# A change to a kernel

A Trainium2 kernel in Tile. Each change is traced through the code before it is run; then its result is given, and at the end why.

## The inputs

From the reference program:

~~~python
D_MODEL = 1024
BATCH = 1
SEQ = 256
DEPTH = 2
GRID_W = 64
CTX_LEN = 256
EPS = 1e-6
ROPE_BASE = 10000.0
MLA_HEADS = 8
MLA_NOPE = 64
MLA_ROPE = 32
MLA_V = 64
MLA_Q_RANK = 256
MLA_KV_RANK = 128
Q_BLOCK = 128
RET_HEADS = 4
RET_DK = 64
RET_DV = 128
RET_CHUNK = 128
GLA_HEADS = 4
GLA_DK = 64
GLA_DV = 128
GLA_GATE_RANK = 16
GLA_TAU = 16.0
GLA_CHUNK = 64
N_BRANCH = 3
BRANCH_W = 512
D_FF = 2816
N_EXPERTS = 8
TOP_K = 2
N_DENSE = (DEPTH + 1) // 2
N_MOE = DEPTH // 2
IN_SPLITS = (
    MLA_Q_RANK, MLA_KV_RANK, MLA_ROPE,
    RET_HEADS * RET_DK, RET_HEADS * RET_DK, RET_HEADS * RET_DV, RET_HEADS * RET_DV,
    GLA_HEADS * GLA_DK, GLA_HEADS * GLA_DK, GLA_HEADS * GLA_DV, GLA_HEADS * GLA_DV,
    2 * GLA_GATE_RANK,
    N_BRANCH * D_MODEL,
)
IN_TOTAL = sum(IN_SPLITS)
kernel_name = 'hybrid_mla_retnet_gla_moe_prefix_dit'
~~~

The reference program's inputs, by name, type and shape:

~~~text
x: float32 [1, 256, 1024]
c: float32 [1, 1024]
ctx: float32 [1, 256, 1024]
c_ctx: float32 [1024]
mod_w: float32 [2, 1024, 6144]
mod_b: float32 [2, 6144]
norm1_w: float32 [2, 1024]
norm2_w: float32 [2, 1024]
w_in: float32 [2, 1024, 6592]
mla_q_norm: float32 [2, 256]
mla_w_uq: float32 [2, 256, 768]
mla_kv_norm: float32 [2, 128]
mla_w_ukv: float32 [2, 128, 1024]
ret_decay_logit: float32 [2, 2, 4]
ret_norm_w: float32 [2, 512]
gla_w_gate: float32 [2, 2, 16, 256]
gla_b_gate: float32 [2, 2, 256]
gla_norm_w: float32 [2, 512]
w_branch: float32 [2, 3, 512, 1024]
w_out: float32 [2, 1024, 1024]
ffn_w_gate: float32 [1, 1024, 2816]
ffn_w_up: float32 [1, 1024, 2816]
ffn_w_down: float32 [1, 2816, 1024]
moe_router: float32 [1, 1024, 8]
moe_w_gate: float32 [1, 8, 1024, 2816]
moe_w_up: float32 [1, 8, 1024, 2816]
moe_w_down: float32 [1, 8, 2816, 1024]
final_norm_w: float32 [1024]
~~~

## The kernel

This version passes the check below. Parts that the changes do not touch are left out, as marked.

~~~python
from contextlib import ExitStack
import numpy as np
import concourse.bass as bass
import concourse.tile as tile
from concourse import mybir
F32 = mybir.dt.float32
F32R = mybir.dt.float32r
I32 = mybir.dt.int32
AF = mybir.ActivationFunctionType
OP = mybir.AluOpType
AX = mybir.AxisListType.X
D = 1024
KT = D // 128
CTX = 256
NT = 4
EPS = 1e-6
GRID_W = 64
IN_TOTAL = 6592
C_CQ, C_RQ, C_RK, C_RV, C_RG, C_GQ, C_GK, C_GV, C_GR, C_GZ, C_BG = (
    0, 416, 672, 928, 1440, 1952, 2208, 2464, 2976, 3488, 3520)
FF = 2816
NFT = FF // 128
NE = 8
MLA_SCALE = 96.0 ** -0.5
S1 = ((3, 2, 2), 5, 9)
S2 = ((15, 3, 2), 7, 3)
BIG = 4
AHEAD = 2
def _constants():
# ... lines 30 to 32 left out
    def put(name, a):
        a = np.asarray(a, f).reshape(128, -1)
        off[name] = (sum(c.shape[1] for c in cols), a.shape[1])
        cols.append(a)
    put("ident", np.eye(128))
    def angles(pos, half):
        inv = (f(10000.0) ** (-np.arange(half, dtype=f) / f(half))).astype(f)
        ang = pos.astype(f)[:, None] * inv[None, :]
        return np.cos(ang).astype(f), np.sin(ang).astype(f)
    mc, ms, rc, rs = [], [], [], []
    for t in range(2):
        pos = t * 128 + p
        cr, sr = angles(pos // GRID_W, 8)
        cc, sc = angles(pos % GRID_W, 8)
        mc.append(np.concatenate([cr, cr, cc, cc], 1))
        ms.append(np.concatenate([-sr, sr, -sc, sc], 1))
        c, s = angles(pos, 32)
        rc.append(np.concatenate([c, c], 1))
        rs.append(np.concatenate([-s, s], 1))
    put("sel2", (p[:, None] % 32) == np.arange(2)[None, :])
    put("mcos", np.concatenate(mc, 1))
    put("msin", np.concatenate(ms, 1))
    put("rcos", np.concatenate(rc, 1))
    put("rsin", np.concatenate(rs, 1))
    q = np.arange(256)
    put("dist", np.stack([q[None, :] - (k * 128 + p)[:, None] for k in range(2)], 1))
    s_, i_ = p[:, None], p[None, :]
    blk = i_ // 64
    same = (s_ // 64) == blk
    def rng(lo, hi):
        return ((s_ > lo) & (s_ <= hi)).astype(f)
    c = blk * 64 + 31
    fwd = [rng(-1, i_), rng(i_, 127), rng(c, i_) - rng(i_, c),
           np.where(i_ >= 64, rng(63, i_), rng(i_, 63))]
    def rng2(lo, hi):
        return ((s_ >= lo) & (s_ < hi)).astype(f)
    c = blk * 64 + 32
    bwd = [rng2(i_, 128), rng2(0, i_), rng2(i_, c) - rng2(c, i_),
           np.where(i_ < 64, rng2(i_, 64), rng2(64, i_))]
    put("gm0", np.concatenate(fwd, 1) / 16.0)
    put("gm1", np.concatenate(bwd, 1) / 16.0)
    put("mfb", np.concatenate([np.where(same, (i_ >= s_), 1.0), same & (i_ <= s_)], 1))
    put("upper", s_ < i_)
    put("iota", np.broadcast_to(np.arange(128), (128, 128)))
    put("iota4", np.broadcast_to(128 + np.arange(128) % 32, (128, 128)))
    e = np.arange(8)
    put("place", np.broadcast_to(e, (128, 8)))
    put("tie", np.broadcast_to(7 - np.arange(7), (128, 7)))
    cap = np.full(8, 128)
    cap[BIG] = 160
    put("cap", np.broadcast_to(cap, (128, 8)))
    put("elt", np.broadcast_to((e[None, :] < e[:, None]).reshape(1, 64), (128, 64)))
    return np.ascontiguousarray(np.concatenate(cols, 1)), off
CST, COFF = _constants()
class Kern:
    def __init__(s, tc, A, out, dbg=None):
        s.tc, s.nc, s.A, s.out, s.dbg = tc, tc.nc, A, out, dbg or {}
        s.n = 0
        s.sz = {}
        s.usage = False
        s.nw, s.every = 0, 0
        s.mload = s.mmm = None
    def t(s, pool, shape, dt=F32, tag=None, bufs=None):
        s.n += 1
        b4 = int(np.prod(shape[1:])) * 4
        o = s.sz.get(tag, (0, 0))
        s.sz[tag] = (max(b4, o[0]), max(bufs or 1, o[1]))
        kw = {} if bufs is None else {"bufs": bufs}
        return pool.tile(list(shape), dt, name=f"{tag}_{s.n}", tag=tag, **kw)
    def ps(s, tag):
        return s.t(s.pp, [128, 512], F32, tag, s.psb[tag])
    def dump(s, name, ap):
        if name in s.dbg:
            s.nc.sync.dma_start(s.dbg[name], ap)
    def cst(s, name, shape=None):
        return s.cm[name]
    def consts(s, pool, names):
        o0 = COFF[names[0]][0]
        o1 = sum(COFF[names[-1]])
        c = s.t(pool, [128, o1 - o0], F32, "c_" + names[0], 1)
        s.nc.gpsimd.dma_start(c, s.A["cst"][:, o0:o1])
        for n in names:
            o, w = COFF[n]
            s.cm[n] = c[:, o - o0:o - o0 + w]
    def region(s, name):
        return s.tc.tile_pool(name=f"{name}{s.n}", bufs=1, reuse_waits="tile")
    def load(s, out, in_):
        s.last = s.nc.sync.dma_start(out, in_).ins
    def copy(s, eng, out, in_):
        if eng == "a":
            s.nc.scalar.copy(out, in_)
        else:
            s.nc.vector.tensor_copy(out, in_)
    def split(s, hi, lo, src):
        s.nc.scalar.copy(hi, src)
        s.nc.vector.tensor_tensor(lo, src, hi.bitcast(F32), OP.subtract)
    def weight(s, src, scale=None, raws=None):
        a, b = src.shape[1], src.shape[2]
        hi = s.t(s.ring, [128, a, b], F32R, "wh", s.rb[1])
        lo = s.t(s.ring, [128, a, b], F32R, "wl", s.rb[2])
        st = (a + 1) // 2
        for k in range(0, a, st):
            n = min(st, a - k)
            raw = s.t(s.ring, [128, n, b], F32, "raw", s.rb[0])
            s.load(raw, src[:, k:k + n])
            if raws is not None:
                raws += [raw[:, j] for j in range(n)]
            if scale is None:
                s.split(hi[:, k:k + n], lo[:, k:k + n], raw)
            else:
                for j in range(n):
                    f = scale[:, k + j:k + j + 1]
                    s.nc.scalar.mul(hi[:, k + j], raw[:, j], f)
                    s.nc.vector.scalar_tensor_tensor(lo[:, k + j], raw[:, j], f, hi[:, k + j].bitcast(F32),
                                                     OP.mult, OP.subtract)
        return hi, lo
    def mm3(s, ps, l, r, first, last):
        m = s.nc.tensor.matmul
        m(ps, l[0], r[0], start=first, stop=False)
        m(ps, l[0], r[1], start=False, stop=False)
        m(ps, l[1], r[0], start=False, stop=last)
    def mmw(s, ps, items, first, last, wleft):
        m = s.nc.tensor.matmul
        ops = []
        for l, r in items:
            ops.append((l[0], r[0]))
            ops.append((l[0], r[1]) if wleft else (l[1], r[0]))
        for l, r in items:
            ops.append((l[1], r[0]) if wleft else (l[0], r[1]))
        for i, (l, r) in enumerate(ops):
            m(ps, l, r, start=first and i == 0, stop=last and i == len(ops) - 1)
    def rsqrt(s, out, v, n):
        s.nc.vector.tensor_scalar(v, v, EPS, None, OP.add)
        s.nc.gpsimd.tensor_tensor(out, v, s.mhalf[:, :n], OP.pow)
    def small(s, n, tag="sm"):
        return s.t(s.cp, [128, n], F32, f"{tag}{n}", 6)
    def start(s):
        nc, A = s.nc, s.A
        cp = s.cp
        s.cm = {}
        s.consts(cp, ["ident", "sel2"])
        s.ident = s.cst("ident")
        s.vrow = {}
        s.nrow = 0
        s.vcol = cp.tile([128, 128], F32, name="vcol")
        s.vectors(nc.scalar, ("c", "c_ctx"))
        th = cp.tile([128, 16], F32, name="th")
        nc.scalar.activation(th, s.vcol[:, 0:16], AF.Tanh, scale=0.5)
        nc.vector.scalar_tensor_tensor(th, th, 1.0, s.vcol[:, 0:16], OP.add, OP.mult)
        s.cond = cp.tile([128, KT, 32], F32, name="cond")
        nc.vector.memset(s.cond, 0.0)
        nc.vector.tensor_scalar(s.cond[:, :, 0:2], th.rearrange("p (s k) -> p k s", s=2), 0.5, None, OP.mult)
        s.mhalf = cp.tile([128, 8], F32, name="mhalf")
        nc.gpsimd.memset(s.mhalf, -0.5)
        s.one = cp.tile([128, 1], F32, name="one")
        nc.gpsimd.memset(s.one, 1.0)
        s.vectors(nc.scalar, ("norm1_w", "norm2_w"))
    def vectors(s, q, names):
        nc = s.nc
        rows = s.t(s.sb, [128, 128], F32, "t2", s.nt2)
        r0 = s.nrow
        for name in names:
            a = s.A[name]
            n = int(np.prod(a.shape)) // 128
            if len(a.shape) == 2:
                a = a.rearrange("l (r p) -> (l r) p", p=128)
            else:
                a = a.rearrange("(r p) -> r p", p=128)
            q.dma_start(rows[s.nrow - r0:s.nrow - r0 + n, :], a)
            s.vrow[name] = (s.nrow, n)
            s.nrow += n
        n = s.nrow - r0
        ps = s.ps("tr")
        nc.tensor.transpose(ps[:, :n], rows[:n], s.ident[:n, :n])
        nc.vector.tensor_copy(s.vcol[:, r0:r0 + n], ps[:, :n])
    def head_norms(s):
        s.vectors(s.nc.gpsimd, ("mla_q_norm", "mla_kv_norm", "ret_norm_w", "gla_norm_w"))
        s.hn = s.cp.tile([128, 16], F32, name="hn")
        r0 = s.vrow["ret_norm_w"][0]
        s.nc.vector.tensor_scalar(s.hn, s.vcol[:, r0:r0 + 16], 0.5, None, OP.mult)
    def vc(s, name, l, per):
        r = s.vrow[name][0] + l * per
        return s.vcol[:, r:r + per]
    def mod_start(s):
        nc = s.nc
        rows = s.t(s.sb, [96, 128], F32, "t2", s.nt2)
        nc.scalar.dma_start(rows, s.A["mod_b"].rearrange("l (r p) -> (l r) p", p=128))
        ps = s.ps("tr")
        nc.tensor.transpose(ps[:, :96], rows, s.ident[:96, :96])
        s.bcol = s.cp.tile([128, 2, 48], F32, name="bcol")
        nc.vector.tensor_copy(s.bcol, ps[:, :96].rearrange("p (l r) -> p l r", l=2))
        s.modc = [s.cp.tile([128, 48, 2], F32, name=f"modc{l}") for l in range(2)]
        s.mods = [(l, c) for l in range(2) for c in range(48) if (l, c) >= (0, 16)]
    def mod_load(s, raw, l, c, n):
        s.load(raw, s.A["mod_w"][l].rearrange("(k p) c -> p k c", p=128)[:, :, c * 128:(c + n) * 128])
        return l, c, n, raw
    def mod_mm(s, l, c, n, raw):
        nc = s.nc
        ps = s.ps("mm")
        w = n * 128
        for k in range(KT):
            j = 32 * (k % 4)
            nc.tensor.matmul(ps[j:j + 32, :w], s.cond[:, k, :], raw[:, k, :], start=(k < 4), stop=(k >= 4))
        part = s.t(s.sb, [128, 512], F32, "t2", s.nt2)
        nc.scalar.copy(part[:, :w], ps[:, :w])
        return l, c, n, part
    def mod_fin(s, l, c, n, part):
        nc = s.nc
        pt = s.ps("mm")
        for b in range(n):
            nc.tensor.matmul(pt[:, 2 * b:2 * b + 2], part[:, b * 128:(b + 1) * 128], s.cst("sel2"),
                             start=True, stop=True)
        nc.vector.tensor_tensor(s.modc[l][:, c:c + n, :], pt[:, :2 * n].rearrange("p (b s) -> p b s", b=n),
                                s.bcol[:, l, c:c + n].unsqueeze(2).to_broadcast([128, n, 2]), OP.add)
    def mod_acc(s, l, c, n, raw):
        v = s.nc.vector
        acc = s.t(s.sb, [128, 2, 128], F32, "mpart", 1)
        for st in range(2):
            v.tensor_scalar(acc[:, st], raw[:, 0], s.cond[:, 0, st:st + 1], None, OP.mult)
            for k in range(1, KT):
                v.scalar_tensor_tensor(acc[:, st], raw[:, k], s.cond[:, k, st:st + 1], acc[:, st], OP.mult, OP.add)
        return l, c, n, acc
    def mod_col(s, l, c, n, acc):
        nc = s.nc
        pt = s.ps("mm")
        for st in range(2):
            nc.tensor.matmul(pt[:, st:st + 1], acc[:, st], s.one, start=True, stop=True)
        nc.vector.tensor_scalar(s.modc[l][:, c], pt[:, 0:2], s.bcol[:, l, c:c + 1], None, OP.add)
    def tick(s):
        s.nw += 1
        if s.every and s.nw % s.every == 0:
            s.trickle()
    def trickle(s):
        ld, mm = s.mload, s.mmm
        s.mload = s.mmm = None
        if mm:
            s.mod_col(*mm)
        if ld:
            s.mmm = s.mod_acc(*ld)
        if s.mods:
            l, c = s.mods.pop(0)
            s.mload = s.mod_load(s.t(s.sb, [128, KT, 128], F32, "mraw", 1), l, c, 1)
    def mod_until(s, l, c):
        while any(x < (l, c) for x in [m[:2] for m in (s.mmm, s.mload) if m] + s.mods[:1]):
            s.trickle()
    def mod_scale(s, l, part, w, out=None, k0=0, k1=KT):
        out = s.t(s.cp, [128, KT, 2], F32, "cola", 2) if out is None else out
        n = k1 - k0
        s.nc.vector.scalar_tensor_tensor(out[:, k0:k1], s.modc[l][:, part * 8 + k0:part * 8 + k1], 1.0,
                                         w[:, k0:k1].unsqueeze(2).to_broadcast([128, n, 2]), OP.add, OP.mult)
        return out
    def mod_shift(s, l, part):
        return s.modc[l][:, part * 8:part * 8 + 8]
    def mod_rows(s, l, part, k, f=1.0, pool=None):
        nc = s.nc
        g = s.t(pool or s.rg, [128, 1024], F32, f"grow{k}", 1)
        for j in range(2):
            ps = s.ps("sc")
            for b in range(4):
                i = part * 8 + j * 4 + b
                nc.tensor.matmul(ps[:, b * 128:(b + 1) * 128], s.modc[l][:, i, k:k + 1].to_broadcast([128, 128]),
                                 s.ident, start=True, stop=True)
            nc.scalar.mul(g[:, j * 512:(j + 1) * 512], ps, f)
        return g
    def norm_xn(s, x, out):
        nc = s.nc
        v, r = s.small(1), s.small(1)
        nc.scalar.activation(out, x, AF.Square, scale=1.0 / 32.0, accum_out=v)
        s.rsqrt(r, v, 1)
        nc.vector.tensor_scalar(out, x, r, None, OP.mult)
        return r
    def norm_u(s, xn, tiles, a, b):
        u = s.u_tiles()
        for st in (1, 0):
            if (0 if st else 2) in tiles:
                for k in range(0, KT, 2):
                    s.u_part(u, xn, a, b, st, k)
        return u
    def u_tiles(s):
        return s.t(s.sb, [128, KT, 512], F32R, "uh", 1), s.t(s.sb, [128, KT, 512], F32R, "ul", 1)
    def u_part(s, u, xn, a, b, st, k0):
        nc = s.nc
        t0 = 0 if st else 2
        c = slice(t0 * 128, t0 * 128 + 256)
        ps = s.ps("tr")
        uf = s.t(s.sb, [128, 512], F32, "t2", s.nt2)
        for j in range(2):
            k, o = k0 + j, j * 256
            for t in range(2):
# ... lines 322 to 329 left out
        s.split(u[0][:, k0:k0 + 2, c], u[1][:, k0:k0 + 2, c], uf.rearrange("p (k c) -> p k c", k=2))
    def nat(s, chunks, n, act, tiles, evac, tag="mm"):
        kk = sum(c[3] for c in chunks)
        for t in tiles:
            ps = s.ps(tag)
            i = 0
            sl = slice(t * 128, (t + 1) * 128)
            for hi, lo, k0, nk in chunks:
                s.mmw(ps[:, :n], [((act[0][:, k0 + k, sl], act[1][:, k0 + k, sl]), (hi[:, k, :n], lo[:, k, :n]))
                                  for k in range(nk)], i == 0, i + nk == kk, False)
                i += nk
            evac(t, ps)
            s.tick()
    def tra(s, chunks, m0, M, act, c0, c1, ps=None):
        ps = s.ps("mm") if ps is None else ps
        kk = sum(c[3] for c in chunks)
        i = 0
        for hi, lo, k0, nk in chunks:
            s.mmw(ps[:M, c0:c1], [((hi[:, k, m0:m0 + M], lo[:, k, m0:m0 + M]),
                                   (act[0][:, k0 + k, c0:c1], act[1][:, k0 + k, c0:c1])) for k in range(nk)],
                  i == 0, i + nk == kk, True)
            i += nk
        s.tick()
        return ps
    def wcols(s, w, c0, n, scale=None, raws=None):
        K = w.shape[0] // 128
        v = w.rearrange("(k p) c -> p k c", p=128)
        step = min(K, max(1, 2048 // n))
        out = []
        for k0 in range(0, K, step):
            nk = min(step, K - k0)
            hi, lo = s.weight(v[:, k0:k0 + nk, c0:c0 + n], None if scale is None else scale[:, k0:k0 + nk], raws)
            out.append((hi, lo, k0, nk))
        return out
    def rope(s, x, nh, w, half, cos, sin):
        nc = s.nc
        g = w // (2 * half)
        a = s.t(s.sb, [128, 512], F32, "t2", s.nt2)[:, :nh * w].rearrange("p (h w) -> p h w", h=nh)
        b = s.t(s.sb, [128, 512], F32, "t2", s.nt2)[:, :nh * w].rearrange("p (h w) -> p h w", h=nh)
        cb = cos.unsqueeze(1).to_broadcast([128, nh, w])
        nc.vector.tensor_tensor(a, x, cb, OP.mult)
# ... lines 371 to 377 left out
    def s8(s, dt=F32, shape=(128, 4, 512)):
        return s.t(s.sb, shape, dt, "s8", s.ns8)
    def mla_in(s, l, u, TQ):
        nc, A = s.nc, s.A
# ... lines 382 to 385 left out
        def evac(t, ps):
            qq = t in TQ
            v, r = s.small(2), s.small(2)
            j = s.t(s.sb, [128, 512], F32, "t2", s.nt2)
            if qq:
                nc.scalar.activation(j[:, :256], ps[:, 0:256], AF.Square, scale=1.0 / 16.0, accum_out=v[:, 0:1])
# ... lines 392 to 394 left out
            s.rsqrt(r[:, lo:2], v[:, lo:2], 2 - lo)
            cn = s.t(s.sb, [128, 512], F32, "t2", s.nt2)
            if qq:
                nc.vector.tensor_scalar(cn[:, 0:256], ps[:, 0:256], r[:, 0:1], None, OP.mult)
            nc.vector.tensor_scalar(cn[:, 256:384], ps[:, 256:384], r[:, 1:2], None, OP.mult)
            kr = s.t(s.sb, [128, 1, 32], F32, "kr", NT)
            s.kr[t] = kr
            nc.scalar.copy(kr[:, 0], ps[:, 384:416])
# ... lines 403 to 413 left out
    def mla_up(s, l, TQ):
# ... lines 415 to 421 left out
        for t in range(NT):
            sl = slice(t * 128, (t + 1) * 128)
            if t in TQ:
                qn = s.t(s.rg, [128, 8, 96], F32, "qn", 2)
                for h0, nh in ((0, 5), (5, 3)):
                    ps = s.ps("mm")
                    n = nh * 96
                    i = 0
# ... lines 430 to 447 left out
            cs = (s.cqh[:, 2, sl], s.cql[:, 2, sl])
            ps = s.ps("mm")
            s.mm3(ps, cs, (hv[:, :, 0:64], lv[:, :, 0:64]), True, True)
            s.copy("v", kn[:, :, 0:64], ps.rearrange("p (h d) -> p h d", d=64))
            nc.gpsimd.tensor_copy(kn[:, :, 64:96], s.kr[t].to_broadcast([128, 8, 32]))
            ps = s.ps("mm")
            s.mm3(ps, cs, (hv[:, :, 64:128], lv[:, :, 64:128]), True, True)
            s.copy("a", vv[:, t], ps)
# ... lines 456 to 498 left out
    def silu_gate(s, l, c, o, u, TQ):
        nc = s.nc
        def evac(t, ps):
            th = s.t(s.sb, [128, 512], F32, "th", 4)
            nc.scalar.activation(th, ps, AF.Tanh, scale=0.5)
            nc.vector.scalar_tensor_tensor(th, th, 1.0, ps, OP.add, OP.mult)
            nc.vector.tensor_tensor(o[:, t], o[:, t], th, OP.mult)
        s.nat(s.wcols(s.A["w_in"][l], c, 512), 512, u, TQ, evac)
    def ret_in(s, l, u, TQ):
        nc, A = s.nc, s.A
        qkT = s.s8()
        def evac(t, ps):
            lo = 0 if t in TQ else 256
            x = s.t(s.sb, [128, 512], F32, "t2", s.nt2)
            s.copy("a", x[:, lo:], ps[:, lo:])
            if t >= 2:
                s.rope(x.rearrange("p (h d) -> p h d", d=64), 8, 64, 32,
                       s.cst("rcos")[:, (t - 2) * 64:(t - 1) * 64], s.cst("rsin")[:, (t - 2) * 64:(t - 1) * 64])
            pt = s.ps("tr")
            b0 = lo // 128
            for b in range(b0, 4):
                nc.tensor.transpose(pt[:, b * 128:(b + 1) * 128], x[:, b * 128:(b + 1) * 128], s.ident)
            s.copy("v", qkT[:, b0:, t * 128:(t + 1) * 128], pt[:, lo:].rearrange("p (b q) -> p b q", q=128))
        ch = s.wcols(A["w_in"][l], C_RQ, 512)
        for t in range(NT):
            lo = 0 if t in TQ else 256
            ps = s.ps("mm")
            i = 0
            for hi, lw, k0, nk in ch:
                for k in range(nk):
                    sl = slice(t * 128, (t + 1) * 128)
                    s.mm3(ps[:, lo:], (u[0][:, k0 + k, sl], u[1][:, k0 + k, sl]),
                          (hi[:, k, lo:], lw[:, k, lo:]), i == 0, i == KT - 1)
                    i += 1
            evac(t, ps)
            s.tick()
        return qkT
    def ret_decay(s):
        nc = s.nc
        x = s.cp.tile([128, 16], F32, name="rdl")
        src = s.A["ret_decay_logit"].rearrange("l d h -> (l d h)").unsqueeze(0).to_broadcast([128, 16])
        nc.gpsimd.dma_start(x, src)
        e = s.cp.tile([128, 16], F32, name="rde")
        nc.scalar.activation(e, x, AF.Abs)
        nc.scalar.activation(e, e, AF.Exp, scale=-1.0)
        nc.scalar.activation(e, e, AF.Ln, bias=1.0)
        s.lg = s.cp.tile([128, 16], F32, name="rlg")
        nc.vector.scalar_tensor_tensor(s.lg, x, 0.0, e, OP.min, OP.subtract)
        s.lgn = s.cp.tile([128, 16], F32, name="rlgn")
        nc.vector.tensor_scalar(s.lgn, s.lg, -1.0, None, OP.mult)
        s.lg256 = s.cp.tile([128, 16], F32, name="rl256")
        nc.vector.tensor_scalar(s.lg256, s.lg, 256.0, None, OP.mult)
    def ret_head_D(s, l, h):
# ... lines 552 to 555 left out
        D1 = s.t(s.rg, [128, 512], F32, "D", 3)
        tmp = s.t(s.sb, [128, 512], F32, "t2", s.nt2)
        nc.vector.tensor_scalar(tmp, d, 0.0, s.lg[:, f:f + 1], OP.max, OP.mult)
        nc.vector.tensor_scalar(D0, d, 0.0, s.lgn[:, b:b + 1], OP.min, OP.mult)
        nc.vector.tensor_tensor(D0, D0, tmp, OP.add)
        nc.scalar.activation(D0, D0, AF.Exp)
        nc.vector.scalar_tensor_tensor(D0, d, 0.0, D0, OP.is_equal, OP.add)
        t2 = s.t(s.sb, [128, 512], F32, "t2", s.nt2)
        nc.scalar.activation(D1, d, AF.Exp, bias=s.lg256[:, f:f + 1], scale=s.lg[:, f:f + 1])
        nc.scalar.activation(t2, d, AF.Exp, bias=s.lg256[:, b:b + 1], scale=s.lgn[:, b:b + 1])
        nc.gpsimd.tensor_tensor(D1, D1, t2, OP.add)
        return D0, D1
    def ret_core(s, l, qkT, rv, out, need_ctx):
        nc = s.nc
        T0 = 0 if need_ctx else 2
        for h in range(4):
# ... lines 572 to 577 left out
            for kts, q0, Dm, o in blocks:
                ps = s.ps("sc")
                for j, kt in enumerate(kts):
                    nc.tensor.matmul(ps[:, j * 256:(j + 1) * 256], kk[:, kt * 128:(kt + 1) * 128],
                                     qq[:, q0:q0 + 256], start=True, stop=True)
                nc.vector.scalar_tensor_tensor(Am[:, o:o + 2].rearrange("p a b -> p (a b)"), ps, 0.125, Dm,
                                               OP.mult, OP.mult)
            O = s.ps("sc")
            for t in range(T0, NT):
                srcs = [(0, 0), (1, 1)] if t < 2 else [(2, 0), (3, 1), (4, 2), (5, 3)]
                q0 = (t % 2) * 128
                for i, (a, kt) in enumerate(srcs):
                    nc.tensor.matmul(O[:, t * 128:(t + 1) * 128], Am[:, a, q0:q0 + 128],
                                     rv[:, kt, h * 128:(h + 1) * 128], start=(i == 0), stop=(i == len(srcs) - 1))
            n = NT - T0
            st, mv, r = s.t(s.sb, [128, 4, 6], F32, "bst", 2), s.t(s.sb, [128, 4, 2], F32, "bmv", 2), s.small(4)
            for t in range(T0, NT):
                nc.vector.bn_stats(st[:, t], O[:, t * 128:(t + 1) * 128])
                nc.vector.bn_aggr(mv[:, t], st[:, t])
            var = s.small(4)
            nc.vector.tensor_scalar(var[:, T0:], mv[:, T0:, 1], EPS, None, OP.add)
            nc.gpsimd.tensor_tensor(r[:, T0:], var[:, T0:], s.mhalf[:, :n], OP.pow)
            for t in range(T0, NT):
                sl = slice(t * 128, (t + 1) * 128)
                nc.vector.tensor_scalar(out[:, t, h * 128:(h + 1) * 128], O[:, sl], mv[:, t, 0:1], r[:, t:t + 1],
                                        OP.subtract, OP.mult)
    def yT(s, y, tiles):
        nc = s.nc
        yh = s.s8(F32R)
        yl = s.s8(F32R)
        for t in tiles:
            pt = s.ps("tr")
            for b in range(4):
                nc.tensor.transpose(pt[:, b * 128:(b + 1) * 128], y[:, t, b * 128:(b + 1) * 128], s.ident)
            sl = slice(t * 128, (t + 1) * 128)
            s.split(yh[:, :, sl], yl[:, :, sl], pt.rearrange("p (b q) -> p b q", q=128))
        return yh, yl
    def gla_in(s, l, u, TQ):
# ... lines 616 to 618 left out
        gz, wg = gzw[:, 0], gzw[:, 1]
        nc.gpsimd.memset(gz[32:33], 1.0)
        nc.gpsimd.memset(wg, 0.0)
        for d in range(2):
            nc.gpsimd.dma_start(wg[16 * d:16 * d + 16, 256 * d:256 * d + 256], A["gla_w_gate"][l, d])
        nc.gpsimd.dma_start(wg[32:33, :], A["gla_b_gate"][l].rearrange("d c -> (d c)").unsqueeze(0))
        ps = s.tra(s.wcols(A["w_in"][l], C_GZ, 32), 0, 32, u, 0, 512)
        s.copy("a", gz[0:32], ps[0:32])
        la, e = s.s8(), s.s8()
        for t in range(NT):
            ps = s.ps("mm")
            nc.tensor.matmul(ps, gz[:, t * 128:(t + 1) * 128], wg, start=True, stop=True)
            nc.scalar.activation(e[:, t], ps, AF.Abs)
# ... lines 632 to 647 left out
    def gla_states(s):
        S = []
        for d in range(2):
            S.append([])
            for p in range(2):
                S[d].append([])
                for v in range(2):
                    x = s.t(s.rg, [128, 256], F32, f"S{d}{p}{v}", 1)
                    s.nc.gpsimd.memset(x, 0.0)
                    S[d][p].append(x)
        return S
    def gla_core(s, la, gqk, gv, out, need_ctx):
        nc = s.nc
        S = s.gla_states()
# ... lines 662 to 665 left out
        def prep(t, d, q_on):
            r = []
            buf = s.s8(F32, (128, 2, 5, 128))
            for p in range(2):
# ... lines 670 to 676 left out
                q, k = gqk[:, p, sl], gqk[:, 2 + p, sl]
                dec = s.t(s.sb, [128, 1], F32, "gdec", 8)
                e = 127 if d == 0 else 0
                nc.gpsimd.tensor_copy(dec, ex[:, 0, e:e + 1])
                kk = buf[:, p, 0:2]
                qq = off = None
                if q_on:
# ... lines 684 to 688 left out
                    a, b = (slice(64, 128), slice(0, 64)) if d == 0 else (slice(0, 64), slice(64, 128))
                    nc.gpsimd.tensor_tensor(off[:, a], q[:, a], ex[:, 3, a], OP.mult)
                    nc.gpsimd.tensor_tensor(off[:, b], k[:, b], ex[:, 3, b], OP.mult)
                else:
                    nc.vector.tensor_tensor(kk[:, 0], k, ex[:, 1], OP.mult)
                r.append((qq, kk, off, dec))
            pre[t, d] = r
        def update(t, d):
# ... lines 697 to 718 left out
        def state(d):
            return None if seen[d] == 0 else [S[d][p][seen[d] % 2] for p in range(2)]
        def output(t, sts):
            am = s.t(s.rg, [128, 4, 128], F32, "gA", 1)
            v4 = lambda x: x.rearrange("p (h q) -> p h q", h=4)
            for g in range(2):
                X = s.ps("sc")
                pb = 64 * g
                for p in range(2):
# ... lines 728 to 735 left out
                    nc.tensor.matmul(X[64:128, o:o + 64], of[:, 64:128], of[:, 0:64], start=True, stop=True)
                ab = s.t(s.sb, [128, 512], F32, "t2", s.nt2).rearrange("p (h q) -> p h q", h=2)
                nc.vector.tensor_tensor(ab, X.rearrange("p (h q) -> p h q", h=2),
                                        s.cst("mfb").unsqueeze(1).to_broadcast([128, 2, 256]), OP.mult)
                nc.gpsimd.tensor_tensor(am[:, g::2], ab[:, :, 0:128], ab[:, :, 128:256], OP.add)
            O = s.ps("sc")
            for p in range(2):
# ... lines 743 to 749 left out
                for h in (2 * p, 2 * p + 1):
                    nc.tensor.matmul(O[:, h * 128:(h + 1) * 128], am[:, h], gv[:, t, h * 128:(h + 1) * 128],
                                     start=False, stop=True, skip_group_check=True)
            sq = s.t(s.sb, [128, 512], F32, "t2", s.nt2)
            nc.scalar.activation(sq, O, AF.Square, scale=128.0 ** -0.5)
            v, r = s.small(4), s.small(4)
# ... lines 756 to 784 left out
    def gates(s, l, i, half, u, c0):
        ths = []
        wg = s.wcols(s.A["w_in"][l], C_BG + i * 1024 + half * 512, 512)
        for m in range(4):
            ps = s.tra(wg, m * 128, 128, u, c0, 512)
            th = s.t(s.sb, [128, 512], F32, "th", 4)
            s.nc.scalar.activation(th[:, c0:], ps[:, c0:], AF.Tanh, scale=0.5)
            ths.append(th)
        return ths
    def branch(s, l, i, y, u, z, c0, scale, first, ths):
        nc, A = s.nc, s.A
        for half in range(2):
# ... lines 797 to 799 left out
            for m in range(4):
                th = ths[m]
                ps = s.tra(wb, m * 128, 128, y, c0, 512)
                zz = z[half][:, m, c0:]
                if first:
                    nc.vector.scalar_tensor_tensor(zz, th[:, c0:], 1.0, ps[:, c0:], OP.add, OP.mult)
                else:
                    nc.vector.scalar_tensor_tensor(th[:, c0:], th[:, c0:], 1.0, ps[:, c0:], OP.add, OP.mult)
                    nc.vector.tensor_tensor(zz, zz, th[:, c0:], OP.add)
    def zsplit(s, z, c0):
        zh, zl = [], []
        for half in range(2):
            h, lo = s.s8(F32R), s.s8(F32R)
            for m in range(4):
                s.split(h[:, m, c0:], lo[:, m, c0:], z[half][:, m, c0:])
            zh.append(h)
            zl.append(lo)
        return zh, zl
    def gated_add(s, x, ps, g):
        tmp = s.t(s.sb, [128, 512], F32, "t2", s.nt2)
        s.nc.vector.tensor_tensor(tmp, ps, g, OP.mult)
        s.nc.vector.tensor_tensor(x, x, tmp, OP.add)
    def out_proj(s, l, z, x, g, tiles):
        A = s.A
        zh, zl = z
        for half in range(2):
            w = s.wcols(A["w_out"][l], half * 512, 512)
            for t in tiles:
                sl = slice(t * 128, (t + 1) * 128)
                ps = s.ps("mm")
                for k in range(KT):
                    hi, lo, k0, nk = w[k // 4]
                    s.mm3(ps, (zh[k // 4][:, k % 4, sl], zl[k // 4][:, k % 4, sl]),
                          (hi[:, k - k0], lo[:, k - k0]), k == 0, k == KT - 1)
                s.gated_add(x[t][:, half * 512:(half + 1) * 512], ps,
                            g[0 if t >= 2 else 1][:, half * 512:(half + 1) * 512])
                s.tick()
    def ffn(s, v, x, g):
# ... lines 838 to 840 left out
        for f0, nf in [(0, 2)] + [(f, 4) for f in range(2, NFT, 4)]:
            hh, hl = s.s8(F32R), s.s8(F32R)
            for m in range(nf):
                if m % 2 == 0:
                    G = s.wcols(wg, (f0 + m) * 128, 256)
                    U = s.wcols(wu, (f0 + m) * 128, 256)
# ... lines 847 to 851 left out
                else:
                    pg = s.tra(G, o, 128, v, 0, 512)
                    pu = s.tra(U, o, 128, v, 0, 512)
                h = s.t(s.sb, [128, 512], F32, "t2", s.nt2)
                nc.scalar.activation(h, pg, AF.Silu)
                nc.vector.tensor_tensor(h, h, pu, OP.mult)
                s.split(hh[:, m], hl[:, m], h)
            W = [s.weight(dv[:, f0:f0 + nf, half * 512:(half + 1) * 512]) for half in range(2)]
# ... lines 860 to 863 left out
            for t, half in order:
                sl, cs = slice(t * 128, (t + 1) * 128), slice(half * 512, (half + 1) * 512)
                hi, lo = W[half]
                ps = s.ps("mm")
                for k in range(nf):
                    s.mm3(ps, (hh[:, k, sl], hl[:, k, sl]), (hi[:, k], lo[:, k]), k == 0, k == nf - 1)
                s.gated_add(x[t][:, cs], ps, g[0 if t >= 2 else 1][:, cs])
    def route(s, xn, x_tiles, a, b):
        nc, A = s.nc, s.A
        rw = s.rw
        lt = s.ps("sc")
        ub = s.s8(F32, (128, KT, 256))
        for k in range(KT):
            if k % 2 == 0:
                ps = s.ps("tr")
# ... lines 879 to 884 left out
            else:
                nc.scalar.activation(u, ps[:, o:o + 256], AF.Identity, bias=b[:, k, 0:1], scale=a[:, k, 0:1])
        for k in range(KT):
            nc.tensor.matmul(lt[:NE, :256], rw[:, k], ub[:, k], start=(k == 0), stop=(k == KT - 1))
        lts = s.t(s.rg, [NE, 256], F32, "lts", 1)
        nc.scalar.copy(lts, lt[:NE, :256])
# ... lines 891 to 893 left out
        L = s.t(s.rg, [128, 2, NE], F32, "lg", 1)
# ... lines 895 to 930 left out
    def order(s):
        nc = s.nc
        V, N = s.V, NE - 1
        W = s.W = s.t(s.hp, [128, 6, NE], F32, "W", 1)
# ... lines 935 to 953 left out
    def background(s):
        if s.bg:
            try:
                next(s.bg[0])
            except StopIteration:
                s.bg.pop(0)
    def finish(s):
        while s.bg:
            s.background()
    def onehots(s, iota, pos, gate, name):
        nc = s.nc
        OH, OHT = [], s.t(s.rg, [128, 256], F32R, name + "t", 2)
        gs = s.t(s.rg, [128, 1], F32, name + "g", 3)
        for i in range(2):
            oh = s.t(s.rg, [128, 128], F32R, name, 2)
            nc.vector.tensor_scalar(oh, iota, pos[:, i], None, OP.is_equal)
            OH.append(oh)
        yield OH, OHT, gs
        pt = s.ps("tr").bitcast(F32R)
# ... lines 973 to 980 left out
    def dispatch(s, st, pos, gate, extra):
        nc = s.nc
        st["extra"] = extra
        xh, xl = s.xs
        one = s.onehots(s.cst("iota"), pos, gate, "oh")
        OH, st["oht"], st["gs"] = next(one)
        if extra:
            one2 = s.onehots(s.cst("iota4"), pos, gate, "oi")
            OH2, st["oht2"], st["gs2"] = next(one2)
            u2 = st["u2"] = s.t(s.rg, [128, KT, 32], F32, "u2", 1)
            st["acc"] = s.s8(F32, (128, 2, 512))
        eu = s.s8(F32R, (128, 2, KT, 128))
        uh, ul = st["u"] = eu[:, 0], eu[:, 1]
        yield
        next(one)
        yield
        if extra:
            next(one2)
            yield
        for half in range(2):
            for oh, n in [(OH, 128)] + ([(OH2, 32)] if extra else []):
                ps = s.ps("sc")
                for i in range(2):
                    for x in (xh, xl):
                        nc.tensor.matmul(ps[:n], oh[i][:, :n], x[i][:, half * 512:(half + 1) * 512],
                                         start=(i == 0 and x is xh), stop=(i == 1 and x is xl))
                xg = s.t(s.sb, [128, 512], F32, "t2", s.nt2)
                nc.scalar.copy(xg[:n], ps[:n])
                yield
# ... lines 1010 to 1012 left out
                if n == 128:
                    uf = s.t(s.sb, [128, 512], F32, "t2", s.nt2).rearrange("p (q c) -> p q c", q=4)
                for q in range(4):
                    k = half * 4 + q
# ... lines 1017 to 1021 left out
    def moe_weights(s, n, expert):
        prev = None
        def down(wd, f0):
            for half in range(2):
                yield wd[:, f0:min(f0 + 4, NFT), half * 512:(half + 1) * 512]
        for p in range(n):
# ... lines 1028 to 1031 left out
            for f0 in range(0, NFT, 4):
                for m in range(2):
                    for k0 in range(0, KT, 4):
                        yield w[m][:, k0:k0 + 4, f0 * 128:min(f0 + 4, NFT) * 128]
                if prev:
# ... lines 1037 to 1039 left out
    def ahead(s, raws):
        while len(s.wq) <= AHEAD:
            src = next(s.wgen, None)
            if src is None:
                break
            r = []
            s.wq.append((s.weight(src, None, r), r))
        w, r = s.wq.pop(0)
        if raws is not None:
            raws += r
        return w
    def gate_up(s, st, f0):
# ... lines 1052 to 1056 left out
        for w in range(2):
            raws = [] if st["extra"] else None
            ps = s.ps("mm")
            for k0 in range(0, KT, 4):
                hi, lo = s.ahead(raws)
                s.mmw(ps[:, :n], [((u[0][:, k0 + k], u[1][:, k0 + k]), (hi[:, k, :n], lo[:, k, :n]))
                                  for k in range(4)], k0 == 0, k0 + 4 == KT, False)
            pss.append(ps)
            s.background()
            if raws:
                ps = s.ps("mm")
                for k in range(KT):
                    for m in range(nf):
                        nc.tensor.matmul(ps[32 * m:32 * m + 32, :128], st["u2"][:, k], raws[k][:, m * 128:(m + 1) * 128],
                                         start=(k == 0), stop=(k == KT - 1))
                x = s.t(s.rg, [128, 128], F32, "g2", 2)
                v = 32 * nf
                if ext:
                    nc.vector.tensor_tensor(x[:v], ext[0][:v], ps[:v, :128], OP.mult)
                else:
                    nc.scalar.activation(x[:v], ps[:v, :128], AF.Silu)
                ext.append(x)
        if ext:
            pt = s.ps("tr")
            nc.tensor.transpose(pt[:, :v], ext[1][:v], s.ident[:v, :v])
            h2 = s.t(s.rg, [128, 4, 32], F32, "h2", 2)
            nc.vector.tensor_copy(h2[:, :nf].rearrange("p m c -> p (m c)"), pt[:, :v])
        th = s.t(s.sb, [128, 512], F32, "t2", s.nt2)
        h = s.t(s.sb, [128, 512], F32, "t2", s.nt2)
        nc.scalar.activation(th[:, :n], pss[0][:, :n], AF.Silu)
        nc.vector.tensor_tensor(h[:, :n], th[:, :n], pss[1][:, :n], OP.mult)
        return st, f0, nf, h, h2 if ext else None
    def hidden(s, st, f0, nf, h, h2):
        nc = s.nc
        pt = s.ps("tr")
        for m in range(nf):
            nc.tensor.transpose(pt[:, m * 128:(m + 1) * 128], h[:, m * 128:(m + 1) * 128], s.ident)
        hb = s.t(s.rg, [128, 2, 4, 128], F32R, "hh", 3)
        hh, hl = hb[:, 0], hb[:, 1]
        s.split(hh[:, :nf], hl[:, :nf], pt[:, :nf * 128].rearrange("p (m c) -> p m c", c=128))
        return st, f0, nf, hh, hl, h2
    def down(s, st, f0, nf, hh, hl, h2):
# ... lines 1099 to 1101 left out
        for half in range(2):
# ... lines 1103 to 1107 left out
            if raws:
                ps = s.ps("mm")
                for k in range(nf):
                    nc.tensor.matmul(ps[32 * k:32 * k + 32, :], h2[:, k], raws[k], start=True, stop=True)
                a = st["acc"][:32 * nf, half]
                if f0 == 0:
                    nc.vector.tensor_copy(a, ps[:32 * nf])
                else:
                    nc.vector.tensor_tensor(a, a, ps[:32 * nf], OP.add)
        if f0 + nf == NFT:
# ... lines 1118 to 1123 left out
            if st["extra"]:
                a = st["acc"].rearrange("p a b -> p (a b)")
                nc.vector.tensor_scalar(a, a, st["gs2"], None, OP.mult)
    def combine(s, st, first):
        nc = s.nc
        yh, yl = st["y"]
        for i in range(2):
            sl = slice(i * 128, (i + 1) * 128)
            for half in range(2):
                ps = s.ps("mm")
                nc.tensor.matmul(ps, st["oht"][:, sl], yh[:, half], start=True, stop=False)
                nc.tensor.matmul(ps, st["oht"][:, sl], yl[:, half], start=False, stop=not st["extra"])
                if st["extra"]:
                    nc.tensor.matmul(ps, st["oht2"][:, sl].bitcast(F32), st["acc"][:, half], start=False, stop=True)
                av = s.acc[i][:, half * 512:(half + 1) * 512]
                if first:
                    nc.scalar.copy(av, ps)
# ... lines 1141 to 1179 left out
    def run(s, stop=None):
        tc, nc, A = s.tc, s.nc, s.A
        es = ExitStack()
        s.cp = es.enter_context(tc.tile_pool(name="const", bufs=1))
        s.pp = es.enter_context(tc.tile_pool(name="ps", bufs=1, space=bass.MemoryType.PSUM))
        s.psb = {"mm": 3, "tr": 2, "sc": 3}
        s.es = es
        with es:
            s.phase1()
            s.phase2()
    def pools(s, name, rb, nt2, ns8):
        es = ExitStack()
        s.sb = es.enter_context(s.tc.tile_pool(name="sb" + name, bufs=1, reuse_waits="tile"))
        s.ring = es.enter_context(s.tc.tile_pool(name="ring" + name, bufs=1, reuse_waits="tile"))
        s.rb, s.nt2, s.ns8 = rb, nt2, ns8
        return es
    def phase1(s):
        nc, A = s.nc, s.A
        with s.pools("1", *S1):
# ... lines 1199 to 1203 left out
            sh, w = s.mod_shift(0, 0), s.vc("norm1_w", 0, 8)
            a = s.t(s.cp, [128, KT, 2], F32, "cola", 2)
            pend = []
            for c in range(0, KT + 4, 2):
                if c < KT:
                    new = [s.mod_mm(*s.mod_load(s.s8(F32, (128, KT, 256)), 0, p + c, 2)) for p in (0, 8)]
                if 2 <= c <= KT:
                    for x in pend:
                        s.mod_fin(*x)
# ... lines 1213 to 1217 left out
            s.head_norms()
            s.every = 2
            with s.tc.issue_after(s.last):
                s.consts(s.cp, ["rcos", "rsin"])
                z = s.layer(0, u, list(range(NT)))
            s.xp = s.es.enter_context(s.tc.tile_pool(name="xres", bufs=1, side="right", reuse_waits="tile"))
            with s.region("ffn") as s.rg:
                with s.tc.issue_after(s.last):
                    x = s.load_x(s.xp)
                s.mod_until(0, 24)
                if s.usage: print("nw", s.nw, len(s.mods))
                g = [s.mod_rows(0, 2, k, 0.5) for k in range(2)]
                s.out_proj(0, z, x, g, list(range(NT)))
# ... lines 1231 to 1245 left out
            with s.region("out") as s.rg:
# ... lines 1247 to 1252 left out
                s.mb = s.mod_shift(1, 3)
        s.x, s.every = x, 0
    def phase2(s):
        nc, A = s.nc, s.A
        x = s.x
        with s.region("hold") as s.hp:
            s.consts(s.hp, ["upper", "iota", "iota4", "place", "tie", "cap", "elt"])
            s.ones = s.t(s.hp, [128, 128], F32, "ones", 1)
            nc.gpsimd.memset(s.ones, 1.0)
            s.identr = s.t(s.hp, [128, 128], F32R, "identr", 1)
            nc.vector.tensor_copy(s.identr, s.ident)
            s.rw = s.t(s.hp, [128, KT, NE], F32, "rw", 1)
            nc.gpsimd.dma_start(s.rw, A["moe_router"][0].rearrange("(k p) e -> p k e", p=128))
            g = s.mod_rows(1, 5, 0, pool=s.hp)
            s.moe(x)
            with s.pools("4", (1, 1, 1), 2, 2), s.region("fin") as s.rg:
                for i in range(2):
                    nc.vector.tensor_tensor(s.acc[i], s.acc[i], g, OP.mult)
                    nc.vector.tensor_tensor(x[2 + i], x[2 + i], s.acc[i], OP.add)
                fw = s.t(s.rg, [128, 1024], F32, "fw", 1)
                nc.gpsimd.dma_start(fw, A["final_norm_w"].unsqueeze(0).to_broadcast([128, 1024]))
                o = s.norm_all(x, (2, 3))
                for i in range(2):
# ... lines 1276 to 1279 left out
    def load_ctx(s, x):
        xt = s.s8(F32, (128, 2, 1024))
        s.load(xt, s.A["ctx"][0].rearrange("(t p) c -> p t c", p=128))
        x[0], x[1] = xt[:, 0], xt[:, 1]
    def load_x(s, pool=None):
        x = {}
        s.load_ctx(x)
        xt = s.s8(F32, (128, 2, 1024)) if pool is None else s.t(pool, [128, 2, 1024], F32, "xres", 1)
        s.load(xt, s.A["x"][0].rearrange("(t p) c -> p t c", p=128))
        x[2], x[3] = xt[:, 0], xt[:, 1]
        return x
    def norm_all(s, x, tiles):
        xn = {}
        for t in tiles:
            if t % 2 == 0:
                xt = s.s8(F32, (128, 2, 1024))
            xn[t] = xt[:, t % 2]
            s.norm_xn(x[t], xn[t])
        return xn
    def moe(s, x):
        nc = s.nc
        xx = s.t(s.hp, [128, 2, 2, 1024], F32R, "xsplit", 1)
        s.xs = xh, xl = [xx[:, 0, 0], xx[:, 0, 1]], [xx[:, 1, 0], xx[:, 1, 1]]
        at = s.t(s.hp, [128, 2, 1024], F32, "acc", 1)
        s.acc = [at[:, 0], at[:, 1]]
        with s.pools("2", *S2), s.region("moe") as s.rg:
# ... lines 1306 to 1310 left out
            def start(p):
                st = {}
                W, c = (s.V, NE - 1) if p == 0 else (s.W, p)
                s.bg.append(s.dispatch(st, W[:, 2:4, c:c + 1], W[:, 0:2, c:c + 1], p == BIG))
                return st
# ... lines 1316 to 1336 left out
        W = s.W
# ... lines 1338 to 1347 left out
        def value(i, hi, why):
            return nc.values_load(ci[0:1, i, 0:1], min_val=0, max_val=hi, skip_runtime_bounds_check_because=why)
# ... lines 1350 to 1370 left out
_INS = ['x', 'c', 'ctx', 'c_ctx', 'mod_w', 'mod_b', 'norm1_w', 'norm2_w', 'w_in', 'mla_q_norm', 'mla_w_uq',
# ... lines 1372 to 1374 left out
def kernel(**inputs):
# ... lines 1376 to 1379 left out
    for name in _INS + ["cst"]:
# ... lines 1381 to 1384 left out
        A[name] = nc.dram_tensor(f"in_{name}_dram", a.shape, mybir.dt.from_np(a.dtype), kind="ExternalInput").ap()
    out = nc.dram_tensor("out_0_dram", (1, 256, 1024), F32, kind="ExternalOutput").ap()
# ... lines 1387 to 1391 left out
~~~

## The check

Each version is built for the chip and then run in the instruction-level simulator with its race detector on. The run must end, and the outputs must be finite and agree with the reference within bounds. A version can fail by a data race, a semaphore race, a deadlock, NaN or inf, wrong values, a read of memory that it has not written, or a refusal by the build. The simulator fills memory that was never written with NaN and refuses most reads of bytes that still belong to an earlier tile. Tile gives a tile its slot at its first write; tiles of one tag take their slots in the order in which the code first writes them, while other ready work may be reordered; a deadlock over slots is found when the kernel is built.

## Change 1, to the kernel above

~~~diff
--- before.py
+++ after.py
@@ -90,7 +90,7 @@
         s.n = 0
         s.sz = {}
         s.usage = False
-        s.nw, s.every = 0, 0
+        s.nw, s.every, s.macc = 0, 0, []
         s.mload = s.mmm = None
     def t(s, pool, shape, dt=F32, tag=None, bufs=None):
         s.n += 1
@@ -179,9 +179,11 @@
         th = cp.tile([128, 16], F32, name="th")
         nc.scalar.activation(th, s.vcol[:, 0:16], AF.Tanh, scale=0.5)
         nc.vector.scalar_tensor_tensor(th, th, 1.0, s.vcol[:, 0:16], OP.add, OP.mult)
-        s.cond = cp.tile([128, KT, 32], F32, name="cond")
-        nc.vector.memset(s.cond, 0.0)
-        nc.vector.tensor_scalar(s.cond[:, :, 0:2], th.rearrange("p (s k) -> p k s", s=2), 0.5, None, OP.mult)
+        s.cond = cp.tile([128, KT, 2], F32, name="cond")
+        s.cond32 = s.t(s.sb, [128, KT, 32], F32, "th", 4)
+        nc.vector.memset(s.cond32, 0.0)
+        nc.vector.tensor_scalar(s.cond, th.rearrange("p (s k) -> p k s", s=2), 0.5, None, OP.mult)
+        nc.vector.tensor_copy(s.cond32[:, :, 0:2], s.cond)
         s.mhalf = cp.tile([128, 8], F32, name="mhalf")
         nc.gpsimd.memset(s.mhalf, -0.5)
         s.one = cp.tile([128, 1], F32, name="one")
@@ -232,7 +234,7 @@
         w = n * 128
         for k in range(KT):
             j = 32 * (k % 4)
-            nc.tensor.matmul(ps[j:j + 32, :w], s.cond[:, k, :], raw[:, k, :], start=(k < 4), stop=(k >= 4))
+            nc.tensor.matmul(ps[j:j + 32, :w], s.cond32[:, k, :], raw[:, k, :], start=(k < 4), stop=(k >= 4))
         part = s.t(s.sb, [128, 512], F32, "t2", s.nt2)
         nc.scalar.copy(part[:, :w], ps[:, :w])
         return l, c, n, part
@@ -246,18 +248,21 @@
                                 s.bcol[:, l, c:c + n].unsqueeze(2).to_broadcast([128, n, 2]), OP.add)
     def mod_acc(s, l, c, n, raw):
         v = s.nc.vector
-        acc = s.t(s.sb, [128, 2, 128], F32, "mpart", 1)
-        for st in range(2):
+        acc = s.t(s.sb, [128, 2, 128], F32, "mpart", 2)
+        for st in range(1 if (l, c) >= (1, 16) else 2):
             v.tensor_scalar(acc[:, st], raw[:, 0], s.cond[:, 0, st:st + 1], None, OP.mult)
             for k in range(1, KT):
                 v.scalar_tensor_tensor(acc[:, st], raw[:, k], s.cond[:, k, st:st + 1], acc[:, st], OP.mult, OP.add)
         return l, c, n, acc
-    def mod_col(s, l, c, n, acc):
+    def mod_col(s, items):
         nc = s.nc
         pt = s.ps("mm")
-        for st in range(2):
-            nc.tensor.matmul(pt[:, st:st + 1], acc[:, st], s.one, start=True, stop=True)
-        nc.vector.tensor_scalar(s.modc[l][:, c], pt[:, 0:2], s.bcol[:, l, c:c + 1], None, OP.add)
+        for i, (l, c, n, acc) in enumerate(items):
+            for st in range(1 if (l, c) >= (1, 16) else 2):
+                nc.tensor.matmul(pt[:, 2 * i + st:2 * i + st + 1], acc[:, st], s.one, start=True, stop=True)
+        for i, (l, c, n, acc) in enumerate(items):
+            m = 1 if (l, c) >= (1, 16) else 2
+            nc.vector.tensor_scalar(s.modc[l][:, c, :m], pt[:, 2 * i:2 * i + m], s.bcol[:, l, c:c + 1], None, OP.add)
     def tick(s):
         s.nw += 1
         if s.every and s.nw % s.every == 0:
@@ -266,14 +271,17 @@
         ld, mm = s.mload, s.mmm
         s.mload = s.mmm = None
         if mm:
-            s.mod_col(*mm)
+            s.macc.append(mm)
+        if len(s.macc) > (1 if s.mods or ld else 0):
+            s.mod_col(s.macc)
+            s.macc = []
         if ld:
             s.mmm = s.mod_acc(*ld)
         if s.mods:
             l, c = s.mods.pop(0)
             s.mload = s.mod_load(s.t(s.sb, [128, KT, 128], F32, "mraw", 1), l, c, 1)
     def mod_until(s, l, c):
-        while any(x < (l, c) for x in [m[:2] for m in (s.mmm, s.mload) if m] + s.mods[:1]):
+        while any(x < (l, c) for x in [m[:2] for m in s.macc + [m for m in (s.mmm, s.mload) if m]] + s.mods[:1]):
             s.trickle()
     def mod_scale(s, l, part, w, out=None, k0=0, k1=KT):
         out = s.t(s.cp, [128, KT, 2], F32, "cola", 2) if out is None else out
~~~

### Trace

**Step 1. The diff, hunk by hunk.**
- `__init__`: adds the Python list `s.macc`.
- `start`: `s.cond` shrinks from [128, 8, 32] to [128, 8, 2] in the const pool. A new `s.cond32` [128, 8, 32] goes in `s.sb`, tag "th", 4 slots. The memset moves to it, and a vector copy fills its first two columns.
- `mod_mm`: the stationary operand becomes `s.cond32[:, k, :]`.
- `mod_acc`: tag "mpart" goes from 1 to 2 slots. Only stream 0 is computed when `(l, c) >= (1, 16)`.
- `mod_col`: takes a list, writes PSUM columns `2*i+st` of one "mm" bank, and writes `s.modc[l][:, c, :m]`.
- `trickle`: gathers finished sums in `s.macc` and flushes at two, or at the end.
- `mod_until`: also looks at `s.macc`.

**Step 2. Is `cond32` complete before `mod_mm` reads it?** The memset covers [128, 8, 32], 256 words. `tensor_copy(s.cond32[:, :, 0:2], s.cond)` then places the two streams, after `tensor_scalar` has written all 16 words of `s.cond`. `th.rearrange("p (s k) -> p k s", s=2)` has shape [128, 8, 2], equal to `s.cond`. All operands are fp32 in SBUF on the vector engine. The matmul reads 32 columns, all written. For k = 5, j = 32: the output is partitions 32..63 and the stationary slice has 32 columns, as before. The bytes are covered by the memset and the copy.

**Step 3. Does the "th" slot outlive its tile?** `s.sb` already exists in `start`, because `vectors` takes "t2" from it. The tile is 1024 bytes and the other "th" tiles are 2048, so the slot size stays 2048. The printed user of `cond32` is `mod_mm`, called in `phase1` before `s.layer(0, ...)`. Later "th" tiles come from `silu_gate` and `gates`. With four tiles of `gates` live, the fourth needs the slot of `cond32`, whose last reader is a phase 1 matmul that waits for none of them. No cycle arises. The reuse wait is on that matmul.

**Step 4. Can two "mpart" slots deadlock?** Trips, with accumulators A, B, C, D:
- Trip 1: loads A.
- Trip 2: `mod_acc` makes A and loads B.
- Trip 3: `macc = [A]`, length 1, threshold 1 because `s.mods` is non-empty, so no flush; B is made. Two are live.
- Trip 4: `macc = [A, B]`, length 2, flush; then C is made in A's slot. `mod_col` with A's reader is emitted before C's first write.
- Trip 5: `[C]` waits, D is made.

At the end, with `s.mods` empty and `ld` None, the threshold is 0 and the last one or two are flushed. At most two are ever live, so two slots suffice.

**Step 5. The PSUM bank in `mod_col`.** For two items with both streams, the matmuls write columns 0, 1, 2, 3, each with `start=True`. The Trainium skill's PSUM page states that `first_mm` clears the bits of the bank, not its data. Nothing accumulates after these, so earlier columns keep their values. Both vector reads follow all four matmuls in the code, and each reads only `2*i` to `2*i+m`. With m = 1 for item 1, it reads column 2, which was written. Mixed items such as (0, 47) and (1, 0) index their own `l`. The PSUM reads are fully covered.

**Step 6. Can a consumer see a column that is still in `macc`?** `mod_until` compares the pairs in `s.macc + [...]` with the target. For `mod_until(0, 24)` with (0, 23) waiting alone in `macc`, the condition holds, another trickle runs and the flush covers it. The loop ends, because each trickle advances the pipeline and the last one flushes. The calls in left-out lines of `layer` and `phase1` are not visible. The printed call is covered.

**Step 7. Space.** `cond` gives back 960 bytes and "mpart" takes 1024 more, a nominal growth of 64 bytes while pool 1 is open. The total cannot be formed from the printed lines.

**Step 8. Who writes `modc[1][:, c, 1]` for c from 16 to 47?** `s.modc` is created by `s.cp.tile([128, 48, 2], F32, ...)` with no memset. Writers are `mod_fin` and `mod_col`. The printed `mod_fin` path runs for layer 0, parts 0 and 1. `s.mods` holds everything from (0, 16) on, so layer 1 is written by `mod_col` alone. For (1, 15), m = 2 and both streams are written. For (1, 16), m = 1, so column 1 is never written. For (1, 47) the same. Thirty-two words per partition stay unwritten, each tile having its own place in the const pool.

**Step 9. Who reads them?**
- `mod_rows` reads `s.modc[l][:, i, k:k + 1]`. The printed layer 1 call is `s.mod_rows(1, 5, 0, pool=s.hp)`, k = 0: written.
- `mod_shift(1, 3)` returns a slice of both streams, and `route` reads `b[:, k, 0:1]`: written.
- `route` also needs a scale `a`, read as `a[:, k, 0:1]`. The printed builder of such a scale is `mod_scale`, unchanged, which reads `s.modc[l][:, part * 8 + k0:part * 8 + k1]` with both streams into [128, n, 2].

For layer 1 part 4 that is columns 32..39, stream 1 included: eight words per partition that nobody has written. The second stream's result is not used by `route`, but the instruction still reads the unwritten words.

**Step 10. Is that call certain?** The lines beside `s.mb = s.mod_shift(1, 3)` (phase1, partly left out) are not printed, so the call for part 4 is inferred from the pairing with `s.mb` and from `route` needing a scale. `mod_scale` offers no argument that narrows the streams. Any call of it with layer 1 and part 2 or above reads column 1. In the code before the change both streams were written, so this read was covered there.

**Step 11. Weighing.** The slot rotation, the PSUM batching, `cond32` and the wait loop close in steps 2 to 6. The open fault is the shortened stream loop against the full-width read in `mod_scale`. If the call is as the names suggest, it is met on every schedule, near the end of phase 1. The simulator holds NaN there, so the same event could be reported as NaN on the way. By its cause it is a read of memory never written. The remaining chance of passing rests on an unseen scale built another way, or on NaN in an unused column being tolerated. The forecast is a failure by an unwritten read.

Verdict before the run: it reads memory that it has not written, or goes out of bounds (chance of passing: 30 in 100).

### Result

The version read memory that it had not written, or went out of bounds.

~~~text
RuntimeError: Attempt to read data for sbuf tensor modc1_105 (id: 20) accessed memory that's partially uninitialized
~~~

## Trying a fix

Steps 8 and 9 found this fault. The tensor `modc1_105` is `s.modc[1]`, whose stream 1 is unwritten in columns 16 to 47. The likely reader is `mod_scale` for part 4, columns 32 to 39. A repair must stop that read at the streams `mod_col` writes.

~~~diff
--- before.py
+++ after.py
@@ -287,6 +287,7 @@
         out = s.t(s.cp, [128, KT, 2], F32, "cola", 2) if out is None else out
         n = k1 - k0
-        s.nc.vector.scalar_tensor_tensor(out[:, k0:k1], s.modc[l][:, part * 8 + k0:part * 8 + k1], 1.0,
-                                         w[:, k0:k1].unsqueeze(2).to_broadcast([128, n, 2]), OP.add, OP.mult)
+        m = 1 if (l, part) >= (1, 2) else 2
+        s.nc.vector.scalar_tensor_tensor(out[:, k0:k1, :m], s.modc[l][:, part * 8 + k0:part * 8 + k1, :m], 1.0,
+                                         w[:, k0:k1].unsqueeze(2).to_broadcast([128, n, m]), OP.add, OP.mult)
         return out
     def mod_shift(s, l, part):
~~~

The scale now reads only stream 0 from layer 1 part 2 on, the same border as in `mod_col`, and `route` needs just `a[:, k, 0:1]`. No tile, slot or byte is added. The remaining risk is a left-out line that reads stream 1 of the scale or of `s.modc[1]`, and the unknown space total of step 7. A pass is the likelier outcome. Chance of passing: 82 in 100.

The patched version passed the check.

The run confirms that `mod_scale` made the refused read, a guess at left-out lines until then, and it met no other refused read. The patch cures the fault and gives up nothing; no other printed line needs mending. The cause's "A repair must stop that read" is too strong: computing stream 1 again would also cover it, at the price of that part of the change. The patched version was not run on a chip.

## Why change 1 failed

The rule comes from the check: every word that a vector instruction such as this one reads must have been written, whether or not its result is used. Before the change `for st in range(2)` in `mod_acc` and `mod_col` wrote both streams of every column in `s.mods`, which holds all of layer 1. On a chip the stale words would have reached only unused columns of the scale, as the operation is elementwise and the printed layer 1 uses take stream 0; this is reasoned, not run.

The trace in hindsight. Steps 8 and 9 decided it, and they hold. Two examples name states that cannot arise. `s.mods` starts at (0, 16) and `macc` is flushed in twos, so (0, 23) is always the second of its pair and never waits alone (step 6; (0, 22) can), and (0, 47) is never batched with (1, 0) (step 5).

Step 10 inferred the part 4 call from left-out lines. The failing run confirmed the tile; the patched version, in which only `mod_scale` differs, confirms that function as the reader, though not the part number. The doubts of step 11 are settled: the report is the unwritten read, not NaN, and an unused column is not tolerated. The slot rotation, the batched PSUM columns and `cond32` remain in the patched version and pass there, as does the space total that step 7 left open.

To carry over. When a change stops computing one column of a tile because its result is unused, list every instruction that still reads any of that column, in full width or in part; a vector instruction's read whose result is discarded still needs written bytes under this check.
